# A change to a kernel

A Trainium2 kernel in Tile. Each change is traced through the code before it is run; then its result is given, and at the end why.

## The inputs

From the reference program:

~~~python
D_MODEL = 1024
BATCH = 1
SEQ = 512
DEPTH = 2
A_HEADS = 4
A_DK = 128
A_DV = 128
A_KD = A_HEADS * A_DK
A_WIDTH = A_HEADS * A_DV
A_CHUNK = 64
B_Q_HEADS = 8
B_KV_HEADS = 2
B_HEAD_DIM = 64
B_WIDTH = B_Q_HEADS * B_HEAD_DIM
B_KV_WIDTH = B_KV_HEADS * B_HEAD_DIM
WINDOW = 128
ROPE_DIM = B_HEAD_DIM // 4
ROPE_THETA = 500000.0
AB_IN_WIDTH = 2 * A_KD + 2 * A_WIDTH + B_WIDTH + 2 * B_KV_WIDTH
AB_OUT_WIDTH = A_WIDTH + B_WIDTH
POOL_WINDOWS = (2, 4, 8, 16)
POOL_GROUPS = 4
POOL_GROUP = D_MODEL // POOL_GROUPS
D_FF = 2816
CONV_WIDTH = 3
N_EVEN = (DEPTH + 1) // 2
N_ODD = DEPTH // 2
ALPHA = (2.0 * DEPTH) ** 0.25
BETA = (8.0 * DEPTH) ** -0.25
LN_EPS = 1e-5
RMS_EPS = 1e-6
F32 = jnp.float32
CTX_LEN = 256
GRID_W = 64
N_EVEN_2 = (DEPTH + 1) // 2
N_ODD_2 = DEPTH // 2
N_MOD = 6
EPS = 1e-6
MIX_WIDTH = D_MODEL
FOURIER_WIDTH = MIX_WIDTH // 2
FOURIER_GROUPS = 4
FOURIER_GROUP_DIM = FOURIER_WIDTH // FOURIER_GROUPS
GLA_HEADS = 4
GLA_DV = GLA_VAL_WIDTH // GLA_HEADS
def setup_inputs(seed=0):
    out = dict(first_inputs(seed))
    for name, value in second_inputs(seed + 1).items():
        if name != "x":
            out[name + "_2"] = value
    return out
def setup_inputs(seed=0):
    import zlib
    import numpy as np
    out = dict(_drawn_inputs(seed))
    spreads = {}
    factors = {'hgrn_norm_g': 8.0,
     'attn_sinks': 8.0,
     'pool_scale': 8.0,
     'ffn_conv_b': 8.0,
     'g_norm_mix_2': 3.739,
     'g_norm_ffn_2': 3.175,
     'g_norm_final_2': 2.723,
     'g_gla_out_2': 7.183,
     'g_q_2': 8.0,
     'g_k_2': 8.0,
     'b_ffn_conv_2': 3.739}
    for name, (base, spread) in spreads.items():
        noise = np.random.default_rng([zlib.crc32(name.encode()), seed]).standard_normal(out[name].shape)
        drawn = base * np.exp(spread * noise) if base else spread * noise
        out[name] = __import__('jax').numpy.asarray(drawn.astype(out[name].dtype))
    for name, factor in factors.items():
        out[name] = (out[name] * factor).astype(out[name].dtype)
    return out
~~~

## The kernel

This version passes the check below. Parts that the changes do not touch are left out, as marked.

~~~python
from itertools import chain
from contextlib import ExitStack, contextmanager
import numpy as np
import concourse.bass as bass
import concourse.bacc as bacc
import concourse.tile as tile
from concourse import mybir
F32 = mybir.dt.float32
F32R = mybir.dt.float32r
I32 = mybir.dt.int32
U8 = mybir.dt.uint8
AF = mybir.ActivationFunctionType
ALU = mybir.AluOpType
PSUM = bass.MemoryType.PSUM
P = 128
D = 1024
KD = 8
T = 512
TC = 256
# ... lines 20 to 41 left out
    for pair in range(2):
# ... lines 43 to 46 left out
def constants():
# ... lines 48 to 51 left out
    up = []
    for b in LEVELS:
        pair = (s // (2 * b)) == (t // (2 * b))
# ... lines 55 to 84 left out
    for pair in range(2):
# ... lines 86 to 101 left out
def layout(inp):
# ... lines 103 to 140 left out
    a["g_q"] = vec_layout(g("g_q_2"))[:, 0].copy()
    a["g_k"] = vec_layout(g("g_k_2"))[:, 0].copy()
# ... lines 143 to 150 left out
DEBUG = dict(h0a=(128,8,512),oa=(128,4,512),ob=(128,4,512),h0b=(128,8,512),h1b=(128,8,512))
MARKS = []
NRAW = 3
# ... lines 154 to 160 stand in the diff
    def __init__(self, tc, A):
        self.tc = tc
        self.nc = tc.nc
        self.A = A
        self.n = 0
    def nm(self, s):
        self.n += 1
        return f"{s}_{self.n}"
    def pool(self, es, name, bufs=1, **kw):
        return es.enter_context(self.tc.tile_pool(name=name, bufs=bufs, **kw))
    def t(self, pool, shape, tag, dt=F32, bufs=None):
        kw = {} if bufs is None else {"bufs": bufs}
        return pool.tile(shape, dt, tag=tag, name=self.nm(tag), **kw)
    def ps(self, shape=(P, 512), tag=None):
        if tag is None:
            i = self.turn[self.banks] = self.turn.get(self.banks, -1) + 1
            tag = self.banks[i % len(self.banks)]
        return self.psum.tile(list(shape), F32, tag=tag, bufs=NPS[tag], name=self.nm(tag))
    def mm(self, out, l, r, start, stop, **kw):
        self.last = self.nc.tensor.matmul(out, l, r, start=start, stop=stop, **kw)
        return self.last
# ... lines 182 to 187 left out
    def mark(self, s):
        MARKS.append((int(self.nc.get_next_instruction_name().split("-")[1]), s))
# ... lines 190 to 202 left out
    def setup(self, es):
        nc = self.nc
        self.cp = self.pool(es, "cp")
        self.wp = self.pool(es, "wp")
        self.xp = self.pool(es, "xp")
        self.np = self.pool(es, "np")
        self.psum = self.pool(es, "psum", 1, space=PSUM)
        self.bn = None
        self.turn = {}
        self.banks, self.temp = "abcdef", "nt"
        self.fillers, self.credit, self.gate_ins, self.dmas = [], 0, None, []
        for name, w, v in (("ones", P, 1.0), ("onesD", P, 1.0 / D), ("colD", 1, 1.0 / D), ("col128", 1, 1.0 / P),
                           ("mhalf", 4, -0.5)):
# ... lines 216 to 233 stand in the diff
        self.not_before(self.nc.sync.dma_start(t, src))
        return t
    def not_before(self, dma):
        if self.gate_ins is not None:
            self.tc.add_manual_dep(dma.ins, self.gate_ins.ins.name, NOSYNC, reason="not before")
        return dma
    def slot(self):
        return [self.t(self.wp, [P, 1024], x, F32R, bufs=NW) for x in ("wh", "wl")]
    def half(self, src, nk=KD):
        r = self.raw(src, nk * P)
# ... lines 244 to 246 left out
    def wide(self, src):
# ... lines 248 to 257 left out
    def cvec(self, name):
        cv = self.load(name)
# ... lines 260 to 262 left out
    def mod(self, M, cv, w, bias, i, cols=1, width=1024, bufs=2):
        nc = self.nc
        pool = self.mp
        nu = width // 512
        for o in range(0, D, width):
# ... lines 268 to 282 left out
            for j in range(cols):
                ps = self.ps((P, nu * P), "ss")
                ins = None
                for q in range(4):
                    y = self.mm(ps[32 * q:32 * q + 32, :], self.ones[:, 0:32], accs[j][:, q * nu * P:(q + 1) * nu * P],
                                True, True, skip_group_check=True, tile_position=(0, 32 * q))
                    if ins is not None:
                        self.tc.add_manual_dep(y.ins, ins.ins.name, NOSYNC, reason="side by side")
                    ins = y
                row = self.t(self.np, [P, 2, P], "row")[:, :nu]
                nc.scalar.copy(row, ps.rearrange("p (u c) -> p u c", c=P))
                tp = self.ps((P, nu, P), "ss")
                for u in range(nu):
                    nc.tensor.transpose(tp[:, u, :], row[:, u, :], self.ident)
# ... lines 297 to 303 stand in the diff
            c = next(self.fillers[0], None)
            if c is None:
                self.fillers.pop(0)
            else:
                self.credit -= c
# ... lines 309 to 314 stand in the diff
        nc = self.nc
        b = self.ps((P, nch * P), "ss")
        for c in range(0, nch, 2):
            dg = self.t(self.np, [P, 2, P], "dg", bufs=3)
# ... lines 319 to 321 left out
            self.mm(b[:, c * P:(c + 2) * P], self.ones, dg.rearrange("p c q -> p (c q)"), True, True)
        return b
    def power(self, col, nch):
        r = self.t(self.np, [P, 4], "rc", bufs=2)[:, :nch]
        self.nc.gpsimd.tensor_tensor(out=r, in0=col, in1=self.mhalf[:, :nch], op=ALU.pow)
# ... lines 327 to 334 left out
    def feat_rstd(self, sq, n):
        nch = n // P
# ... lines 337 to 341 left out
    def norm_pool(self):
        with self.tc.tile_pool(name=self.nm("bn"), bufs=1, reuse_waits="tile") as p:
            old, self.bn = self.bn, p
            yield
            self.bn = old
    def norm(self, kind, X, c0, n=256):
        return dict(kind=kind, X=X, c0=c0, n=n, s=None, q=None)
    def shift(self, X, c0, n=256, pe=False):
        nc = self.nc
        x = lambda k: X[:, k, c0:c0 + n]
        with self.tc.tile_pool(name=self.nm("shift"), bufs=1, reuse_waits="tile") as p:
# ... lines 353 to 366 left out
        X, c0, n = st["X"], st["c0"], st["n"]
# ... lines 368 to 380 left out
    def norm_end(self, st):
        nc = self.nc
        X, c0, n = st["X"], st["c0"], st["n"]
        nch = n // P
        cc = self.t(self.np, [P, 4], "cc", bufs=2)
        if st["kind"] == "rms":
            o = self.token_sums([st["q"]], self.colD)
            c = cc[:, :nch]
            nc.vector.tensor_scalar(out=c, in0=o[:, 0], scalar1=EPS, scalar2=None, op0=ALU.add)
            return self.spread(self.power(c, nch), nch)
        o = self.token_sums([st["s"], st["q"]], self.colD)
        m, c = cc[:, :nch], cc[:, 2:2 + nch]
        nc.vector.tensor_copy(m, o[:, 0])
        mb = self.spread(m, nch)
        nc.vector.tensor_tensor(out=c, in0=m, in1=m, op=ALU.mult)
        nc.vector.scalar_tensor_tensor(out=c, in0=o[:, 1], scalar=LN_EPS, in1=c, op0=ALU.add, op1=ALU.subtract)
        rb = self.spread(self.power(c, nch), nch)
        for k in range(KD):
            x = X[:, k, c0:c0 + n]
            nc.vector.tensor_tensor(out=x, in0=x, in1=mb, op=ALU.subtract)
        return rb
    def apply(self, out, X, c0, n, A, B, rs):
        for k in range(KD):
            self.apply1(out, X, k, c0, n, A, B, rs)
# ... lines 405 to 417 left out
    def split(self, oh, ol, src):
        self.nc.scalar.copy(oh, src)
        self.nc.vector.tensor_tensor(out=ol, in0=src, in1=oh.bitcast(F32), op=ALU.subtract)
    def ln_residual(self, X, c0, n, A, B, rs, fast=False):
        nc = self.nc
        if not fast:
            rc = self.t(self.bn, [P, 256], "rs", bufs=2)[:, :n]
            nc.scalar.copy(rc, rs)
        for k in range(KD):
            x = X[:, k, c0:c0 + n]
            if fast:
                nc.vector.scalar_tensor_tensor(out=x, in0=x, scalar=A[:, k:k + 1], in1=rs, op0=ALU.mult, op1=ALU.mult)
                nc.scalar.activation(x, x, AF.Identity, bias=B[:, k:k + 1])
            else:
# ... lines 432 to 439 stand in the diff
    def projT(self, w, h, c0=0, n=T, nk=KD):
        ps = self.ps((P, n))
        self.proj(ps, w, [x[:, :, c0:c0 + n] for x in h], nk)
        return ps
    def projN(self, src, hs, put):
        ws = self.wide(src)
        for c, hl in enumerate(hs):
# ... lines 447 to 449 left out
                    self.mm3(o, [x[:, 4 * j + k, :] for x in hl], [x[:, k, :] for x in ws[j]],
                             j == 0 and k == 0, j == 1 and k == 3)
            put(c, o)
# ... lines 453 to 459 stand in the diff
            for c0 in range(0, n, nh):
                st[c0] = self.norm(kind, X, c0)
            for d in range(KD):
                w = self.half(src[d])
                if d < 6:
                    ps = self.ps((P, n))
                    for k in range(KD):
                        self.mm3(ps, [x[:, k, :] for x in w], cat(k), k == 0, k == KD - 1)
                    self.add_out(X, d, 0, n, ps, gv)
                    for c0 in range(0, n, nh):
# ... lines 470 to 475 stand in the diff
                    for k in range(KD):
                        self.mm3(ps, [x[:, k, :] for x in w], [x[:, c0:c0 + nh] for x in cat(k)], k == 0, k == KD - 1)
# ... lines 478 to 491 stand in the diff
            def up_group(f0, f1, first):
                g = (self.t(gp, [P, gmax, tot], "gH", F32R, bufs=2), self.t(gp, [P, gmax, tot], "gL", F32R, bufs=2))
                f = f0
                if first:
                    nf2 = 2
                    n0 = segs[0][3]
                    ws, pss = [], []
                    for i in range(nf2):
                        ws.append([self.half(up[f0 + i, j]) for j in range(2)])
                        pss.append([self.ps((P, n0)) for _ in range(2)])
                    for c0 in range(0, n0, 256):
                        for i in range(nf2):
                            for j in range(2):
                                self.proj(pss[i][j][:, c0:c0 + 256], ws[i][j], [x[:, :, c0:c0 + 256] for x in segs[0][0]])
# ... lines 506 to 531 left out
            def last_down(gs):
# ... lines 533 to 545 left out
                for h, X, gv, n in segs:
                    nh = min(n, 256)
                    for c0 in range(0, n, nh):
                        st[id(X)][c0] = self.norm(kind, X, c0)
                        for d in range(KD):
# ... lines 551 to 554 left out
                            self.add_out(X, d, c0, nh, ps, gv)
# ... lines 556 to 559 left out
            for i, (f0, f1) in enumerate(groups):
                g = up_group(f0, f1, i == 0)
                if i == 0 and kind == "ln":
                    for c0 in (0, 256):
                        self.shift(segs[0][1], c0)
                if prev and i < len(groups) - nlast + 1:
                    down_group(*prev.pop())
# ... lines 567 to 572 stand in the diff
        nc = self.nc
        cw, cb = self.cw1, self.cb1
        def gate(gp, f, pu, pv, n):
            t = self.t(gp, [P, T], "t", bufs=2)[:, :n]
            nc.scalar.activation(t, pu, AF.Identity, scale=cw[:, l, 2, f:f + 1], bias=cb[:, l, f:f + 1])
            for j, sh in ((1, 1), (0, 2)):
                nc.vector.scalar_tensor_tensor(out=t[:, sh:], in0=pu[:, :n - sh], scalar=cw[:, l, j, f:f + 1],
                                               in1=t[:, sh:], op0=ALU.mult, op1=ALU.add)
            nc.scalar.activation(t, t, AF.Silu)
            nc.vector.tensor_tensor(out=t, in0=t, in1=pv, op=ALU.mult)
            return t
        return gate
    def gate2(self, l):
# ... lines 586 to 593 left out
        def gate(gp, f, pg, pv, n):
            t = self.t(gp, [P, T], "t", bufs=2)[:, :n]
            u = self.t(gp, [P, T], "u", bufs=2)[:, :n]
# ... lines 597 to 601 left out
        return gate
    def head_out(self, y, o, g, sil, n):
        nc = self.nc
        sq = self.nt(n)
        nc.scalar.activation(sq, o, AF.Square)
# ... lines 607 to 614 stand in the diff
        pi = self.t(self.tmp, [P, T], self.temp, I32, bufs=NT[self.temp])
        nc.sync.dma_start(pi, self.A["pos"].rearrange("(o t) -> o t", o=1).broadcast_to([P, T]))
        a, k = self.nt(), self.nt()
# ... lines 618 to 621 left out
        nc.vector.tensor_scalar(out=k, in0=k, scalar1=magic, scalar2=None, op0=ALU.add)
        nc.vector.tensor_scalar(out=k, in0=k, scalar1=-magic, scalar2=None, op0=ALU.add)
# ... lines 624 to 636 left out
    def lower_bounds(self):
# ... lines 638 to 645 left out
        nc.vector.tensor_scalar(out=om, in0=lb, scalar1=-1.0, scalar2=1.0, op0=ALU.mult, op1=ALU.add)
        return lb, om
    def even1(self, h, X, gv, kind, st, extra):
        nc = self.nc
        A = self.A
        win = A["w_in"]
        sl = lambda j: slice(j * T, (j + 1) * T)
# ... lines 653 to 659 stand in the diff
            self.nsinks = self.t(ep, [P, 8], "nsinks")
            nc.sync.dma_start(self.nsinks, A["sinks"].broadcast_to([P, 8]))
            nc.vector.tensor_scalar(out=self.nsinks, in0=self.nsinks, scalar1=-1.0, scalar2=None, op0=ALU.mult)
            v = self.t(ep, [P, 4, T], "v")
            sag = self.t(ep, [P, 4, T], "sag")
            lb, om = self.lb, self.om
            PI, kk, q = [[self.t(ep, [P, T], f"{x}{i}") for i in range(4)] for x in ("PI", "kk", "q")]
            es2 = es.enter_context(ExitStack())
            cp = self.pool(es2, "hgrnc", reuse_waits="tile")
            sp = self.pool(es2, "swa", reuse_waits="tile")
            qr = self.t(sp, [P, 4, T], "qr")
            kp = [[self.t(sp, [P, T], f"kp{a}{b}") for b in range(2)] for a in range(2)]
            vd = self.t(sp, [P, 4, 2, 2, 64], "vd")
            done = set()
            cat = []
# ... lines 675 to 684 left out
            def values(j):
                self.projN(win[8 + 2 * j:10 + 2 * j], hs, lambda c, ps: nc.scalar.copy(v[:, c, j * 256:(j + 1) * 256], ps))
            def projections():
                with ExitStack() as es3:
                    rp = self.pool(es3, "rope", reuse_waits="tile")
                    for hd in (1, 2, 3):
                        if hd == 2:
                            values(1)
                            yield
                        yield from gates(hd)
                        done.add(hd)
                        yield
                    yield from self.swa_inputs(h, rp, qr, kp, vd)
                cat.extend([self.cat_tile("hH", T), self.cat_tile("hL", T)])
                self.mark("swaC")
                yield from self.swa(self.pool(es2, "swas", reuse_waits="tile"), qr, kp, vd, cat[1])
            def heads():
                for hd in range(4):
                    while hd not in done:
                        yield
                    self.mark("hgrnC")
                    yield from self.hgrn_head(cp, hd, PI[hd], kk[hd], q[hd], v, sag[:, hd, :])
            for _ in gates(0):
                pass
            for c0 in (0, 256):
                self.shift(X, c0)
# ... lines 711 to 717 stand in the diff
            self.dump("oa", cat[0][0].bitcast(F32))
            self.dump("ob", cat[1][0].bitcast(F32))
            self.mark("out1")
            ct = lambda k: [x[:, k % 4, :] for x in cat[k // 4]]
            yield from self.outproj(A["w_out"], ct, X, gv, T, kind, st)
    def hgrn_head(self, cp, hd, PI, kk, q, v, sil):
        nc = self.nc
        n = T
        att = self.t(cp, [P, 4, P], "att")
        SE = self.t(cp, [P, n], "SE")
        Qs = [self.t(cp, [P, n], f"lvQ{i}") for i in range(2)]
        Ks = [self.t(cp, [P, n], f"lvK{i}") for i in range(2)]
# ... lines 730 to 820 left out
    def swa(self, sp, qr, kp, vd, catB):
        nc = self.nc
        def weights(blk, g):
            lo = 0 if blk else P
            gs = slice(g * 4, g * 4 + 4)
            nm, rsum, es = [self.t(sp, [P, 8], x, bufs=3)[:, gs] for x in ("nm", "rsum", "es")]
# ... lines 827 to 845 left out
        def values(blk, g, Ps):
            nk = 2 if blk else 1
            pts = []
            for b in range(2 - nk, 2):
                tp = self.ps((P, 4, P))
                for i in range(4):
                    nc.tensor.transpose(tp[:, i, :], Ps[:, i, b * P:(b + 1) * P], self.ident)
                pt = self.nt()
                nc.scalar.copy(pt, tp.rearrange("p a q -> p (a q)"))
                pts.append((blk - 1 + b, pt))
            op = self.ps((P, 4, P))
            for n_, (kb, pt) in enumerate(pts):
                self.mm(op, vd[:, kb, g].rearrange("p a d -> p (a d)"), pt, n_ == 0, n_ == nk - 1)
            for b in range(2):
                ix = (slice(64 * b, 64 * b + 64), slice(2 * g, 2 * g + 2), slice(blk * P, (blk + 1) * P))
                self.split(catB[0][ix], catB[1][ix], op[64 * b:64 * b + 64, b::2, :])
# ... lines 862 to 871 left out
    def first_block(self, X):
        nc = self.nc
        A = self.A
        cv = self.cvec("cv1")
        m1b = self.load("mod1b")
        M = [self.t(self.cp, [P, 1, 48], f"M1_{l}") for l in range(2)]
        mod = lambda l, i, **kw: self.mod(M[l], cv, A["mod1"][l], m1b[:, l], i, 1, **kw)
# ... lines 879 to 884 left out
        with ExitStack() as es0:
            self.mp = self.pool(es0, "mp0", reuse_waits="tile")
# ... lines 887 to 919 left out
        self.mp = self.pool(es0, "mp1", reuse_waits="tile")
        st = {}
        vec = None
        for c0 in self.even1(h, X, m(0, 2), "ln", st, chain(*[mod(0, i, width=512) for i in range(2, 6)])):
            if c0 == 0:
                self.mark("ln0a")
                vec = scaled(0, 0, m(0, 4), m(0, 3))
                h = self.hpair()
            self.ln_mid(h, X, c0, vec, st)
# ... lines 929 to 938 stand in the diff
        for _, c0 in self.ffn(A["up1_0"], A["dn1_0"], [(h, X, m(0, 5), T)], groups, self.gate1(0), "ln", st, 1, *RATES[0]):
            rss.append(self.norm_end(st[id(X)][c0]))
        self.mark("pool")
# ... lines 942 to 945 left out
        st = {c0: self.norm("ln", X, c0) for c0 in (0, 256)}
        with ExitStack() as es:
            es.enter_context(self.norm_pool())
            tp = self.pool(es, "pm", reuse_waits="tile")
# ... lines 950 to 970 left out
            def windows(c0):
                for d in range(KD):
# ... lines 973 to 976 left out
                    for i in range(2):
                        o = i * P
                        first = c + i == 0
                        self.mm(ps[:, o:o + P], zd(c + i), band[:, g, 0 if first else 1, 0:P], True, first)
                        if not first:
                            self.mm(ps[:, o:o + 16], zd(c + i - 1), band[:, g, 1, P:], False, True)
# ... lines 983 to 987 left out
            self.mark("ln1a")
            h = self.hpair()
            self.ln_mid(h, X, 0, vec, st)
            windows(256)
            self.ln_mid(h, X, 256, vec, st)
# ... lines 993 to 999 stand in the diff
        a, b, ga, ba = vec
        rs = self.norm_end(st[c0])
        self.apply(h, X, c0, 256, a, b, rs)
        self.ln_residual(X, c0, 256, ga, ba, rs)
    def rms(self, h, X, c0, A, B, st=None, n=256):
        if st is None:
            st = {c0: self.norm("rms", X, c0)}
            for d in range(KD):
# ... lines 1008 to 1021 stand in the diff
            zH, zL = [x.rearrange("p (k c) -> p k c", c=P) for x in self.slot()]
            nc.gpsimd.memset(zH.bitcast(I32), 0)
# ... lines 1024 to 1026 left out
            nc.scalar.copy(zT, self.projT((zH, zL), h, 0, n))
            q = self.t(gp, [P, 2, n], "q")
            k_ = self.t(gp, [P, 2, n], "k")
            v = self.t(gp, [P, nch, 512], "v")
            sr = self.t(gp, [P, 4, n], "sr")
            pq = [self.t(gp, [P, nch, 2, 2, 64], f"pq{i}") for i in range(2)]
            pz = self.t(gp, [P, nch, P], "pz")
            nc.gpsimd.memset(pz, 0.0)
            cat, fin, done = [], [], set()
# ... lines 1036 to 1038 left out
            def values(j):
                self.projN(win[8 + 2 * j:10 + 2 * j], hs, lambda c, ps: nc.scalar.copy(v[:, c, j * 256:(j + 1) * 256], ps))
                done.add(j)
            def others():
# ... lines 1043 to 1047 left out
                values(1)
                yield
                for g in range(4):
                    pair = g // 2
                    u = self.nt(n)
                    nc.scalar.copy(u, self.projT(self.half(win[g]), h, 0, n))
                    yield
                    ps = self.ps((P, nch, P))
                    for c in range(nch):
                        self.mm(ps[:, c, :], u[:, c * P:(c + 1) * P], self.fd[:, pair, :], True, True)
                    nc.scalar.copy(pq[pair][:, :, :, g % 2, :], ps.rearrange("p c (i m) -> p c i m", i=2))
                    o = 64 + 32 * pair
                    row = 64 * (g % 2) + 32 * pair
# ... lines 1061 to 1067 stand in the diff
                for pair in range(2):
                    even, odd = self.ps((P, hn)), self.ps((P, hn))
                    e64 = self.ps((P, hn)) if pair == 0 else None
                    for c in range(nch):
                        ft = self.four_tab(n, c)
                        for i, o in enumerate((even, odd)):
                            self.mm(o, pq[pair][:, c, i].rearrange("p g m -> p (g m)"), ft[:, i, :], c == 0, c == nch - 1)
                        if pair == 0:
                            self.mm(e64, pz[:, c, :], ft[:, 0, :], c == 0, c == nch - 1)
                        yield
                    if pair == 0:
                        nc.scalar.copy(st64, e64)
                    ab = [self.nt(hn) for _ in range(2)]
                    sb = self.nt(hn)
                    nc.scalar.copy(sb, odd)
                    nc.vector.tensor_tensor(out=ab[0], in0=even, in1=sb, op=ALU.subtract)
                    nc.vector.tensor_tensor(out=ab[1], in0=even, in1=sb, op=ALU.add)
                    for i in range(2):
                        mirrored(2 * pair + i, slice(0, P), ab[i], ab[1 - i], n)
                        yield
                    for r in (32 * pair, 64 + 32 * pair):
                        mirrored(2 * pair + 1, slice(r, r + 1), st64, st64, n)
                    yield
            def mirrored(j, rows, first, second, n):
                hn = n // 2 + 1
                oh, ol = [x[rows, j, :] for x in cat[0]]
                self.split(oh[:, :hn], ol[:, :hn], first[rows, :hn])
                self.split(oh[:, hn:], ol[:, hn:], second[rows, hn - 2:0:-1])
            def heads():
                with ExitStack() as es2:
                    gl = self.pool(es2, self.nm("gla"), reuse_waits="tile")
                    for pr in range(2):
                        while pr not in done:
                            yield
                        self.mark(f"glaC{n}")
# ... lines 1103 to 1115 stand in the diff
        return t
    def gla_pair(self, gp, pr, q, k_, v, zT, sr, n, states, last, fins):
        nc = self.nc
        nch = n // P
        tt = nc.vector.tensor_tensor
        ch = lambda x: x.rearrange("p (c t) -> p c t", t=P)
# ... lines 1122 to 1124 left out
        for d in range(2):
            ps = self.ps((P, n))
            self.mm(ps, self.wgate[:, d, pr * P:(pr + 1) * P], zT, True, True)
            b = self.b_gate[:, d, pr:pr + 1]
            e, a = self.nt(n), self.nt(n)
# ... lines 1130 to 1182 left out
        Ss, fin = [], []
        for d in range(2):
# ... lines 1185 to 1205 left out
            for i, c in enumerate(order):
# ... lines 1207 to 1215 left out
                for hh in range(2):
                    s_ = slice(64 * hh, 64 * hh + 64)
                    src = ps[s_, hh * P:(hh + 1) * P]
# ... lines 1219 to 1241 left out
    def qk(self, dst, ps, g, n, C=None, S=None):
# ... lines 1243 to 1246 left out
        nc.scalar.activation(x, ps, AF.Identity, scale=g)
        rs = self.feat_rstd(sq, n)
        if C is None:
            nc.vector.tensor_tensor(out=dst, in0=x, in1=rs, op=ALU.mult)
            return
        y = self.nt(n)
        nc.vector.tensor_tensor(out=x, in0=x, in1=rs, op=ALU.mult)
# ... lines 1254 to 1256 left out
        nc.vector.tensor_tensor(out=dst, in0=x, in1=y, op=ALU.add)
    def attention(self, h, hc, X, gv, st):
        nc = self.nc
        wq = self.A["w_qkv"]
        NK = TC + T
        sc = float(P) ** -0.5
# ... lines 1263 to 1269 stand in the diff
            q = self.t(ap, [P, 8, T], "q")
            es2 = es.enter_context(ExitStack())
            sp = self.pool(es2, "attn_s", reuse_waits="tile")
            C, S = [x.rearrange("p k t -> p (k t)")[:, :T] for x in self.ctx_tiles()[:2]]
# ... lines 1274 to 1277 left out
            def query(hd):
                self.qk(q[:, hd, :], self.projT(self.half(wq[hd]), h), self.g_q, T, C, S)
                done.add(hd)
            def queries():
                for hd in range(1, 8):
                    query(hd)
                    yield
            def scores():
# ... lines 1286 to 1312 left out
            def values():
                for hd in range(8):
                    while hd not in weights:
                        yield
                    Ps = weights[hd]
                    op = self.ps(tag="ss")
                    for kb in range(6):
                        tp = self.ps((P, 4, P))
                        for b in range(4):
                            nc.tensor.transpose(tp[:, b, :], Ps[b][:, kb * P:(kb + 1) * P], self.ident)
                        pt = self.nt()
                        nc.scalar.copy(pt, tp.rearrange("p b q -> p (b q)"))
                        self.mm(op, v[:, kb, hd // 4 * P:(hd // 4 + 1) * P], pt, kb == 0, kb == 5)
                        if kb % 2:
                            yield
                    nc.scalar.copy(q[:, hd, :], op)
            for j in range(2):
                w = self.half(wq[8 + j])
                self.qk(kT[:, j, TC:], self.projT(w, h), self.g_k, T, C, S)
# ... lines 1332 to 1338 stand in the diff
                self.split(cat[0][:, hd, :], cat[1][:, hd, :], q[:, hd, :])
            self.mark("ao")
            yield from self.outproj(self.A["w_ao"], lambda k: [x[:, k, :] for x in cat], X, gv, T, "rms", st)
# ... lines 1342 to 1348 stand in the diff
            setattr(self, n.removeprefix("k_"), self.load(n))
        self.bmask = self.load_mask("k_bmask")
        self.wgate = self.t(self.cp, [P, 2, 256], "wgate")
        nc.vector.memset(self.wgate, 0.0)
        nc.sync.dma_start(self.wgate[0:16], A["w_gate"])
        m2b = self.load("mod2b")
        cv = self.cvec("cv2")
# ... lines 1356 to 1382 stand in the diff
        with self.norm_pool():
            for c0 in (0, 256):
                self.rms(h, X, c0, ax, m(0, 0, 0))
# ... lines 1386 to 1392 stand in the diff
            self.rms(h, X, c0, ax, m(0, 0, 3), st)
        with ExitStack() as es:
# ... lines 1395 to 1401 stand in the diff
            h2 = hc2 = None
            for Xs, c0 in self.ffn(A["up2_0"], A["dn2_0"], [(h, X, m(0, 0, 5), T), (hc, Xc, m(0, 1, 5), TC)], gr,
                                   self.gate2(0), "rms", st, 1, *RATES[2]):
                if Xs is X:
                    if h2 is None:
                        ax = av(self.g_mix[:, 1], 1, 0, 1)
                        ac = av(self.g_mix[:, 1], 1, 1, 1)
                        h2 = self.hpair()
                    self.rms(h2, X, c0, ax, m(1, 0, 0), st[id(X)])
                else:
                    hc2 = (self.t(p, [P, KD, TC], "hcH", F32R), self.t(p, [P, KD, TC], "hcL", F32R))
                    self.rms(hc2, Xc, 0, ac, m(1, 1, 0), st[id(Xc)])
# ... lines 1414 to 1422 left out
        st = {id(X): {}}
        self.mark("ffn2_1")
        for _, c0 in self.ffn(A["up2_1"], A["dn2_1"], [(h, X, m(1, 0, 5), T)], [(0, 6), (6, 12), (12, 18), (18, 22)],
                              self.gate2(1), "rms", st):
            self.mark("nf")
            rs = self.norm_end(st[id(X)][c0])
# ... lines 1429 to 1438 left out
        X = k.t(k.xp, [P, KD, T], "X")
        k.cp0 = k.cp
        k.cp = k.pool(es, "cp1")
        k.es = es
        k.first_block(X)
        k.second_block(X)
def kernel(**inputs):
# ... lines 1446 to 1448 left out
    A = {n: nc.dram_tensor(n, a.shape, mybir.dt.from_np(a.dtype), kind="ExternalInput").ap() for n, a in arrays.items()}
    A["out"] = nc.dram_tensor("out", (P, KD, T), F32, kind="ExternalOutput").ap()
# ... lines 1451 to 1455 left out
~~~

## The check

Each version is built for the chip and then run in the instruction-level simulator with its race detector on. The run must end, and the outputs must be finite and agree with the reference within bounds. A version can fail by a data race, a semaphore race, a deadlock, NaN or inf, wrong values, a read of memory that it has not written, or a refusal by the build. The simulator fills memory that was never written with NaN and refuses most reads of bytes that still belong to an earlier tile. Tile gives a tile its slot at its first write; tiles of one tag take their slots in the order in which the code first writes them, while other ready work may be reordered; a deadlock over slots is found when the kernel is built. The race detector takes semaphore waits and drains, with what follows from them, as order. Queue order serves between TensorE's matmuls and transposes, except in the row-tile case below; on another engine it does not order a compute instruction's write after an earlier compute instruction's read, whatever the distance. It also counts as data races, when nothing orders them, two engines on one PSUM bank and 32-partition quadrant, reads included; two matmuls from different row tiles of one tiling mode into one bank and quadrant; and two Pool instructions in which different Q7 cores both read or both write the same 16 partitions, the cores being counted from each operand's start partition. A wait on an engine's compute instruction covers its earlier compute instructions. Most reads of SBUF or PSUM bytes last written under another tensor's name are refused, padding included.

## Change 1, to the kernel above

~~~diff
--- before.py
+++ after.py
@@ -154,7 +154,8 @@
 NW = 4
 NT = dict(nt=3, nu=4)
 NEX = 2
-RATES = ((4.2, 10), (3.5, 6), (3.5, 0))
+RATES = ((5.2, 2, "abcdef"), (6, 1, "abcd"), (3.5, 0, "abcdef"))
+SIDE = "ef"
 NPS = dict(a=1, b=1, c=1, d=1, e=1, f=1, ss=2)
 NOSYNC = mybir.DependencyInfo(mybir.DependencyClass.NoSync, mybir.DependencyReason.DATA)
 class K:
@@ -216,18 +217,20 @@
             t = self.t(self.cp, [P, w], name)
             nc.vector.memset(t, v)
             setattr(self, name, t)
-    def nt(self, n=512):
-        return self.t(self.tmp, [P, 512], self.temp, bufs=NT[self.temp])[:, :n]
+    def nt(self, n=T):
+        return self.t(self.tmp, [P, self.nt_size], self.temp, bufs=NT[self.temp])[:, :n]
     def weave(self, *threads):
         live = list(threads)
         old = self.banks, self.temp
         while live:
             for th in list(live):
-                gen, self.banks, self.temp, k = th
+                gen, banks, temp, k = th
                 for _ in range(k):
+                    self.banks, self.temp = banks, temp
                     if next(gen, self) is self:
                         live.remove(th)
                         break
+                    yield 1
         self.banks, self.temp = old
     def raw(self, src, n=1024):
         t = self.t(self.wp, [P, 1024], "raw", bufs=NRAW)[:, :n]
@@ -297,7 +300,12 @@
                 nc.vector.tensor_tensor(out=vw(M[:, j, sl]), in0=tp[:, :, ::32].rearrange("p u q -> p q u"),
                                         in1=vw(bias[:, sl]), op=ALU.add)
             yield cols
+    def in_pool(self, gens):
+        with self.tc.tile_pool(name=self.nm("mp"), bufs=1, reuse_waits="tile") as self.mp:
+            for g in gens:
+                yield from g
     def tick(self, budget, left, ins):
+        banks, self.banks = self.banks, SIDE
         self.gate_ins = ins
         self.credit += budget
         while len(self.fillers) > left and self.credit > 0:
@@ -309,6 +317,7 @@
         self.gate_ins = None
         if len(self.fillers) <= left:
             self.credit = 0
+        self.banks = banks
     def v(self, tag, n=KD):
         return self.t(self.cp, [P, n], self.nm("v" + tag))
     def spread(self, col, nch):
@@ -432,8 +441,8 @@
                 nc.gpsimd.tensor_tensor(out=x, in0=x, in1=rc, op=ALU.mult)
                 nc.gpsimd.tensor_scalar(out=x, in0=x, scalar1=A[:, k:k + 1], scalar2=B[:, k:k + 1], op0=ALU.mult,
                                         op1=ALU.add)
-    def hpair(self, n=T):
-        return (self.t(self.xp, [P, KD, n], "hH", F32R), self.t(self.xp, [P, KD, n], "hL", F32R))
+    def hpair(self, n=T, pool=None):
+        return tuple(self.t(pool or self.xp, [P, KD, n], x, F32R) for x in ("hH", "hL"))
     def proj(self, ps, w, h, nk=KD):
         for k in range(nk):
             self.mm3(ps, [x[:, k, :] for x in w], [x(k) if callable(x) else x[:, k, :] for x in h], k == 0, k == nk - 1)
@@ -453,7 +462,7 @@
     def add_out(self, X, d, c0, n, ps, gv):
         x = X[:, d, c0:c0 + n]
         self.nc.vector.scalar_tensor_tensor(out=x, in0=ps, scalar=gv[:, d:d + 1], in1=x, op0=ALU.mult, op1=ALU.add)
-    def outproj(self, src, cat, X, gv, n, kind, st):
+    def outproj(self, src, cat, X, gv, n, kind, st, side=False):
         with self.norm_pool():
             nh = 256
             todo = []
@@ -470,6 +479,8 @@
                         self.norm_add(st[c0], d)
                 else:
                     todo.append((d, w))
+                if side:
+                    yield None
             for c0 in range(0, n, nh):
                 for d, w in todo:
                     ps = self.ps((P, nh))
@@ -478,14 +489,13 @@
                     self.add_out(X, d, c0, nh, ps, gv)
                     self.norm_add(st[c0], d)
                 yield c0
-    def ffn(self, up, dn, segs, groups, gate, kind, st, nlast=1, rate=0, left=0):
+    def ffn(self, up, dn, segs, groups, gate, kind, st, nlast=1, rate=0, left=0, banks="abcdef"):
         nc = self.nc
         tot = sum(s[3] for s in segs)
         gmax = max(b - a for a, b in groups)
         with ExitStack() as es:
             gp = self.pool(es, self.nm("ffn"), reuse_waits="tile")
-            if self.fillers:
-                self.mp = self.pool(es, self.nm("mp"), reuse_waits="tile")
+            old, self.banks = self.banks, banks
             def finish(f, g, f0, o, n, pu, pv):
                 t = gate(gp, f, pu, pv, n)
                 self.split(g[0][:, f - f0, o:o + n], g[1][:, f - f0, o:o + n], t)
@@ -567,6 +577,7 @@
                 prev.append((f0, f1, g))
             while len(self.fillers) > left:
                 self.tick(1, left, self.last)
+            self.banks = old
             with self.norm_pool():
                 yield from last_down(prev)
     def gate1(self, l):
@@ -607,8 +618,8 @@
         rs = self.feat_rstd(sq, n)
         nc.vector.scalar_tensor_tensor(out=y, in0=sil, scalar=g, in1=rs, op0=ALU.mult, op1=ALU.mult)
         nc.vector.tensor_tensor(out=y, in0=y, in1=o, op=ALU.mult)
-    def cat_tile(self, tag, n):
-        t = self.t(self.xp, [P, 2, 4, n], tag, F32R)
+    def cat_tile(self, tag, n, pool=None):
+        t = self.t(pool or self.xp, [P, 2, 4, n], tag, F32R)
         return t[:, 0], t[:, 1]
     def rope_tables(self, C, S):
         nc = self.nc
@@ -653,7 +664,7 @@
         hs = [[x[:, :, c * P:(c + 1) * P] for x in h] for c in range(4)]
         with ExitStack() as es:
             self.mark("hgrnP")
-            self.tmp = self.pool(es, "tmp", reuse_waits="tile")
+            self.tmp, self.nt_size = self.pool(es, "tmp", reuse_waits="tile"), T
             ep = self.pool(es, "hgrn", reuse_waits="tile")
             for n in ("k_swmask", "k_invf", "k_sgn", "k_perm", "hg_g"):
                 setattr(self, n.removeprefix("k_"), self.load(n, pool=ep))
@@ -711,7 +722,8 @@
             values(0)
             self.mask = self.load_mask("k_mask", ep)
             done.add(0)
-            self.weave((projections(), "abc", "nt", 1), (heads(), "def", "nu", 3), (extra, "abc", "nt", NEX))
+            for _ in self.weave((projections(), "abc", "nt", 1), (heads(), "def", "nu", 3), (extra, "abc", "nt", NEX)):
+                pass
             for hd in range(4):
                 self.split(cat[0][0][:, hd, :], cat[0][1][:, hd, :], q[hd])
             es2.close()
@@ -929,10 +941,10 @@
         es0.close()
         self.gate_ins = None
         groups = [(0, 6), (6, 12), (12, 18), (18, 22)]
+        groups2 = [(i, i + 3) for i in range(0, 18, 3)] + [(18, 20), (20, 22)]
         self.dump("h0b", h[0].bitcast(F32))
         self.cp = self.pool(self.es, "cp2", reuse_waits="tile")
-        self.fillers += [mod(1, i) for i in range(6)]
-        self.second_setup()
+        self.second_setup([mod(1, i) for i in range(6)])
         st = {id(X): {}}
         self.mark("ffn1_0")
         rss = []
@@ -993,7 +1005,7 @@
         self.dump("h1b", h[0].bitcast(F32))
         self.mark("ffn1_1")
         st = {id(X): {}}
-        for _, c0 in self.ffn(A["up1_1"], A["dn1_1"], [(h, X, m(1, 5), T)], groups, self.gate1(1), "ln", st, 1, *RATES[1]):
+        for _, c0 in self.ffn(A["up1_1"], A["dn1_1"], [(h, X, m(1, 5), T)], groups2, self.gate1(1), "ln", st, 2, *RATES[1]):
             rs = self.norm_end(st[id(X)][c0])
             self.ln_residual(X, c0, 256, self.ln_g[:, 1, 1], self.ln_b[:, 1, 1], rs)
     def ln_mid(self, h, X, c0, vec, st):
@@ -1008,14 +1020,14 @@
                 self.norm_add(st[c0], d)
         rs = self.norm_end(st[c0])
         self.apply(h, X, c0, n, A, B, rs)
-    def even2(self, h, X, gv, n, states, last, kind, st):
+    def even2(self, h, hp, X, gv, n, states, last, kind, st, banks, side=False):
         nc = self.nc
         nch = n // P
         win = self.A["w_ei"]
         hs = [[x[:, :, c * P:(c + 1) * P] for x in h] for c in range(nch)]
         with ExitStack() as es:
             self.mark(f"e2P{n}")
-            self.tmp = self.pool(es, self.nm("tmp"), reuse_waits="tile")
+            self.tmp, self.nt_size = self.pool(es, self.nm("tmp"), reuse_waits="tile"), n
             gp = self.pool(es, self.nm("even2"), reuse_waits="tile")
             zr = self.t(gp, [P, KD, 16], "zr")
             nc.sync.dma_start(zr, self.A["w_ez"])
@@ -1061,7 +1073,7 @@
                     nc.vector.tensor_copy(pz[:, :, row], ps[:, :, o])
                     nc.gpsimd.memset(pq[pair][:, :, 1, g % 2, 32 * pair:32 * pair + 1], 0.0)
                     yield
-                cat.extend([self.cat_tile("hL", n), self.cat_tile("hH", n)])
+                cat.extend([self.cat_tile("hL", n, hp), self.cat_tile("hH", n, hp)])
                 self.mark(f"four{n}")
                 hn = n // 2 + 1
                 st64 = self.t(gp, [P, hn], "e64")
@@ -1103,13 +1115,15 @@
                         yield from self.gla_pair(gl, pr, q[:, pr, :], k_[:, pr, :], v, zT, sr, n, states, last, fin)
             keys(0)
             values(0)
-            self.weave((others(), "abc", "nt", 1), (heads(), "def", "nu", 2))
+            for c in self.weave((others(), banks[0], "nt", 1), (heads(), banks[1], "nu", 2)):
+                if side:
+                    yield c
             for hd in range(4):
                 self.split(cat[1][0][:, hd, :], cat[1][1][:, hd, :], sr[:, hd, :])
             self.mark(f"eo{n}")
             ct = lambda k: [x[:, k % 4, :] for x in cat[k // 4]]
-            for c0 in self.outproj(self.A["w_eo"], ct, X, gv, n, kind, st):
-                yield c0, fin
+            for c0 in self.outproj(self.A["w_eo"], ct, X, gv, n, kind, st, side):
+                yield 1 if c0 is None else (c0, fin)
     def four_tab(self, n, c):
         t = self.t(self.wp, [P, 1024], "raw", bufs=NRAW)[:, :n + 2].rearrange("p (i t) -> p i t", i=2)
         self.nc.sync.dma_start(t, self.A[f"k_ft{n}"][:, :, c, :])
@@ -1263,7 +1277,7 @@
         hs = [[x[:, :, c * P:(c + 1) * P] for x in y] for y, n in ((hc, 2), (h, 4)) for c in range(n)]
         with ExitStack() as es:
             self.mark("attnP")
-            self.tmp = self.pool(es, "tmp_a", reuse_waits="tile")
+            self.tmp, self.nt_size = self.pool(es, "tmp_a", reuse_waits="tile"), T
             ap = self.pool(es, "attn", reuse_waits="tile")
             kT = self.t(ap, [P, 2, NK], "kT")
             v = self.t(ap, [P, 6, 256], "v")
@@ -1332,7 +1346,8 @@
                 self.qk(kT[:, j, :TC], self.projT(w, hc, 0, TC), self.g_k, TC)
             query(0)
             self.projN(wq[10:12], hs, lambda c, ps: nc.scalar.copy(v[:, c, :], ps))
-            self.weave((queries(), "ab", "nt", 1), (scores(), "cd", "nu", 4), (values(), "ef", "nu", 3))
+            for _ in self.weave((queries(), "ab", "nt", 1), (scores(), "cd", "nu", 4), (values(), "ef", "nu", 3)):
+                pass
             es2.close()
             cat = self.hpair()
             for hd in range(8):
@@ -1342,7 +1357,7 @@
     def ctx_tiles(self):
         t = self.t(self.cp, [P, KD, TC], "Xc")
         return t[:, 0:2], t[:, 2:4], t
-    def second_setup(self):
+    def second_setup(self, mods):
         nc = self.nc
         A = self.A
         for n in ("k_fd", "cw2", "cb2", "g_mix", "g_ffn", "g_fin", "b_gate", "g_gla", "g_q", "g_k"):
@@ -1356,27 +1371,36 @@
         self.M2 = [self.t(self.cp, [P, 2, 48], f"M2_{l}") for l in range(2)]
         self.Xc = self.ctx_tiles()[2]
         nc.sync.dma_start(self.Xc, A["ctxT"])
-        self.fillers += [self.mod(self.M2[l], cv, A["mod2"][l], m2b[:, l], i, 1 if l and i > 1 else 2)
-                         for l in range(2) for i in range(6)]
+        mod = lambda l, i: self.mod(self.M2[l], cv, A["mod2"][l], m2b[:, l], i, 1 if l and i > 1 else 2)
+        self.fillers += [self.in_pool(mods + [mod(0, i) for i in (1, 0, 2)]),
+                         chain(self.context(), self.in_pool([mod(0, i) for i in (3, 4, 5)])),
+                         self.in_pool([mod(1, i) for i in range(6)])]
+    def av(self, g, l, c, i):
+        o = self.v("A2")
+        self.nc.vector.scalar_tensor_tensor(out=o, in0=self.m2(l, c, i), scalar=1.0, in1=g, op0=ALU.add, op1=ALU.mult)
+        return o
+    def m2(self, l, c, i):
+        return self.M2[l][:, c, i * KD:(i + 1) * KD]
+    def context(self):
+        with ExitStack() as es:
+            self.mark("ctxn")
+            hp = self.pool(es, "hcx", reuse_waits="tile")
+            hc = self.hpair(TC, hp)
+            with self.norm_pool():
+                self.rms(hc, self.Xc, 0, self.av(self.g_mix[:, 0], 0, 1, 1), self.m2(0, 1, 0))
+            yield 1
+            stc = {}
+            for x in self.even2(hc, hp, self.Xc, self.m2(0, 1, 2), TC, None, False, "rms", stc, ("e", "f"), True):
+                if x == 1:
+                    yield 1
+                else:
+                    self.states = x[1]
+                    self.rsc = self.t(self.cp, [P, TC], "rsc")
+                    self.nc.scalar.copy(self.rsc, self.norm_end(stc[0]))
     def second_block(self, X):
         nc = self.nc
         A = self.A
-        M = self.M2
-        Xc = self.Xc
-        m = lambda l, c, i: M[l][:, c, i * KD:(i + 1) * KD]
-        def av(g, l, c, i):
-            o = self.v("A2")
-            nc.vector.scalar_tensor_tensor(out=o, in0=m(l, c, i), scalar=1.0, in1=g, op0=ALU.add, op1=ALU.mult)
-            return o
-        self.mark("ctxn")
-        hc = self.hpair(TC)
-        with self.norm_pool():
-            self.rms(hc, Xc, 0, av(self.g_mix[:, 0], 0, 1, 1), m(0, 1, 0))
-        stc = {}
-        for c0, fin in self.even2(hc, Xc, m(0, 1, 2), TC, None, False, "rms", stc):
-            states = fin
-            rsc = self.t(self.cp, [P, TC], "rsc")
-            nc.scalar.copy(rsc, self.norm_end(stc[0]))
+        Xc, m, av = self.Xc, self.m2, self.av
         self.mark("n20")
         h = self.hpair()
         ax = av(self.g_mix[:, 0], 0, 0, 1)
@@ -1386,7 +1410,7 @@
         st = {}
         ax = av(self.g_ffn[:, 0], 0, 0, 4)
         ac = av(self.g_ffn[:, 0], 0, 1, 4)
-        for c0, _ in self.even2(h, X, m(0, 0, 2), T, states, True, "rms", st):
+        for c0, _ in self.even2(h, None, X, m(0, 0, 2), T, self.states, True, "rms", st, ("abc", "def")):
             if c0 == 0:
                 self.mark("n21")
                 h = self.hpair()
@@ -1395,7 +1419,7 @@
             p = self.pool(es, "hcf", reuse_waits="tile")
             hc = (self.t(p, [P, KD, TC], "hcH", F32R), self.t(p, [P, KD, TC], "hcL", F32R))
             with self.norm_pool():
-                self.apply(hc, Xc, 0, TC, ac, m(0, 1, 3), rsc)
+                self.apply(hc, Xc, 0, TC, ac, m(0, 1, 3), self.rsc)
             gr = [(0, 2), (2, 4)] + [(i, i + 3) for i in range(4, 22, 3)]
             st = {id(X): {}, id(Xc): {}}
             self.mark("ffn2_0")
~~~

### Trace

1. Hunks in order.
- `RATES` gains bank strings and new `left` values 2, 1, 0; `SIDE = "ef"`.
- `nt` is sized by `self.nt_size`; `weave` becomes a generator that resets `banks` and `temp` before each `next`.
- `in_pool` opens an `mp` pool inside a generator; `tick` switches to `SIDE` banks.
- `tick` restores the banks.
- `hpair` takes a pool.
- `outproj` gains `side`, then `yield None` after each d.
- `ffn` drops its `mp` pool and sets `self.banks`; it restores them before `last_down`.
- `cat_tile` takes a pool.
- `even1`: `nt_size = T`; `weave` drained.
- `groups2`; the `mod(1, i)` list goes to `second_setup`.
- `ffn1_1` uses `groups2` with `nlast` 2.
- `even2` gains `hp`, `banks`, `side`; `nt_size = n`; cat tiles come from `hp`; it yields from `weave` and `outproj`.
- `attention`: `nt_size = T`; `weave` drained.
- `second_setup` makes three fillers; `av`, `m2`, `context` are new; the context block leaves `second_block`.
- `self.states` and `self.rsc` replace locals.

2. Which filler runs where? The list holds three entries: F0 = `in_pool(mods + mod(0,1), mod(0,0), mod(0,2))`, F1 = `chain(context, in_pool(mod(0,3..5)))`, F2 = `in_pool(mod(1,0..5))`. `ffn1_0` has `left` 2, and `while len(self.fillers) > left` drains F0. `ffn1_1` has `left` 1 and drains F1. `ffn2_0` has `left` 0 and drains F2. The block-1 vectors `m(1, ·)` are written in F0, ahead of the pooling layer and `ffn1_1`. `context` reads `m2(0,1,1)`, `m2(0,1,0)` and `m2(0,1,2)`, all in F0 with `cols` 2. `m(0,·,3..5)`, `self.states` and `self.rsc` come from F1, before `second_block`. `m(1,·,·)` of `M2` is first read after `last_down` yields in `ffn2_0`, which follows the drain. Every moved read has its writer traced earlier.

3. Does `tick` get numbers? It does `self.credit -= c` and takes `None` as exhaustion. `weave` yields 1, `even2` turns `None` into 1, and `context` consumes the `(c0, fin)` tuple without yielding. With n = 256, `range(0, n, nh)` gives one tuple. `x == 1` on a tuple is False. No type fault arises. With `side` False, `outproj` never yields `None`.

4. Pool lifetimes. `in_pool` opens `mp` at the first tick that reaches it, after `ffn` opened `gp`, and closes it when the generator is exhausted. That happens by the drain loop, before `with self.norm_pool()` and before `gp` closes. `hcx`, `tmp`, `even2`, `gla` and `bn` of `context` also open and close inside `gp`. Pools opened by the main thread meanwhile, such as `shift`, open and close between ticks. One interleave remains: `context` may hold pools when the main `shift` runs after group 0, which still nests. `self.bn` is set by the side `outproj` across `yield None`; the main thread's printed use of it is under its own `norm_pool` after the drain. `shift` lines 353 to 366 are left out.

5. Bank state. Main uses "abcd" in `ffn1_1`. `tick` sets "ef" and restores on exit. The side `weave` starts in a tick, so `old` is ("ef", current `temp`), which is what it restores. `self.temp` stays "nu" or "nt" between ticks, but `gate1` takes `t` from `gp` and does not call `nt`. The first `up_group` holds `nf2` x 2 = 4 tiles: a, b, c, d, exactly four tags. `last_down` runs on the restored six.

6. Can `heads` run on the single tag "f"? Printed: `ps = self.ps((P, n))` per d in `gla_pair`, one live tile at that point. `turn["f"] % 1` is always 0, so every tile there needs the previous one released. Lines 1130 to 1241 are left out.

7. Can `others` run on the single tag "e"? In the g loop, `projT` takes tile 1, and `nc.scalar.copy(u, ...)` is its last reader. `ps = self.ps((P, nch, P))` takes tile 2 and is read by the copy to `pq` and the copy to `pz`. These run one after another, so one slot serves.

8. The Fourier part. `even, odd = self.ps((P, hn)), self.ps((P, hn))` and `e64 = self.ps((P, hn))` for pair 0. In the old code the banks were "abc", three distinct tags. Now `banks[0]` is "e" from `("e", "f")`, `weave` sets `self.banks = "e"` before each `next`, and `tag = self.banks[i % 1]` is "e" for all three. `NPS["e"]` is 1. Here n = 256, nch = 2, hn = 129, so each tile is 516 bytes per partition, padded to a bank.

9. Trips for pair 0.
- c = 0: `mm(even, start=True)` is the first write of `even`, which gets the one slot. `mm(odd, start=True)` is the first write of `odd` and needs that slot. `mm(e64)` comes after it in tag order.
- c = 1: `mm(even, stop=True)`, then `odd`, then `e64`.
Even if the c = 1 matmul into `even` is moved ahead, `even` is released only after all its readers. Those are `tensor_tensor(out=ab[0], in0=even, in1=sb, op=subtract)` and the add for `ab[1]`. Both read `sb`, written by `nc.scalar.copy(sb, odd)`, which needs `odd` complete. So `odd` waits for the slot, the slot waits for the release of `even`, the release waits for `sb`, and `sb` waits for `odd`. The cycle runs through data dependencies and holds in any order. Pair 1 has the same cycle with two tiles. Do left-out lines widen the banks? Lines 1061 to 1067 stand in the diff and set no bank, and lines 1068 to 1070 lead straight to the three calls with no `tag`.

10. Main `even2` keeps ("abc", "def"), three tags for `even`, `odd`, `e64`, so that call is free of the cycle.

11. Shapes. With `nt_size` 256, `nt(hn)` slices 129 of 256 columns and `nt(n)` 256 of 256. `nt()` with default 512 is printed only in `rope_tables`, `swa` and `attention`, where the size is T.

12. SBUF in `ffn1_1`. `gmax` falls from 6 to 3: gH and gL go from 2 x 2 x 6 x 2048 = 48 KiB to 24 KiB. Added per partition: `hcx` 16 KiB, `nt`/`nu` 7 KiB, and q, k, v, sr, pq, pz about 17 KiB, plus the `gla` pool. With `nlast` 2 the groups (18,20) and (20,22) match `bufs=2` for the last pair. The resident total cannot be formed from the printed lines.

13. Slot tags that both threads use while they interleave: "wh"/"wl" (4), "raw" (3). The side `outproj` holds two weight pairs for d = 6, 7 across a yield, leaving two for the main thread's up pair. `zH, zL` is consumed by `projT` at once. Where ticks fall in `up_group` is in left-out lines 506 to 531.

14. Weighing. The slot cycle of step 9 rests wholly on printed lines and is certain on every schedule; a deadlock over slots is found at build time, before any simulation. An SBUF overflow from step 12, or a second cycle on "f" or on the weight slots, is possible but not shown. The version is expected to fail by deadlock on PSUM tag "e" between `even` and `odd` in the context call of `even2`.

Verdict before the run: it deadlocks (chance of passing: 2 in 100).

### Result

The version deadlocked.

~~~text
DeadlockException: Deadlock detected!
Tile Xc_3357_18962 (needed by I-18963, InstDMACopy from kernel.py::1288) is waiting for a slot of tag 'Xc' of pool 'cp2' (bufs=1); all of that tag's slots are held by Xc_652_3079.
Tile e_1684_9022 (needed by I-9027, InstMatmult from kernel.py::181) is waiting for a slot of tag 'e' of pool 'psum' (bufs=1); all of that tag's slots are held by e_1683_9021.
Tile raw_1743_9291 (needed by I-9292, InstDMACopy from kernel.py::1129) is waiting for a slot of tag 'raw' of pool 'wp' (bufs=3); all of that tag's slots are held by raw_1686_9024, raw_1696_9054, raw_1742_9287.
If the tiles on a line above must be live at the same time, raise bufs= for their tag or give some of them another tag.
  line 1475, in kernel: with tile.TileContext(nc, schedule_with_timeline_sim=True) as tc:
~~~

## Trying a fix

Step 9 of the trace found this. The second line is its cycle: `e_1683_9021` is `even`, and `e_1684_9022` is `odd`, waited for by matmul I-9027. The `Xc` and `raw` lines are likely waiters behind it. One bank must hold all three sums; 3 x 129 columns fit.

~~~diff
--- before.py
+++ after.py
@@ -1079,13 +1079,23 @@
                 st64 = self.t(gp, [P, hn], "e64")
                 for pair in range(2):
-                    even, odd = self.ps((P, hn)), self.ps((P, hn))
-                    e64 = self.ps((P, hn)) if pair == 0 else None
-                    for c in range(nch):
-                        ft = self.four_tab(n, c)
-                        for i, o in enumerate((even, odd)):
-                            self.mm(o, pq[pair][:, c, i].rearrange("p g m -> p (g m)"), ft[:, i, :], c == 0, c == nch - 1)
-                        if pair == 0:
-                            self.mm(e64, pz[:, c, :], ft[:, 0, :], c == 0, c == nch - 1)
+                    if n < T:
+                        sums = self.ps((P, 3, hn))
+                        even, odd, e64 = [sums[:, i, :] for i in range(3)]
+                        fts = [self.four_tab(n, c) for c in range(nch)]
+                        for i, o in enumerate((even, odd, e64)[:3 - pair]):
+                            for c in range(nch):
+                                w = pz[:, c, :] if i == 2 else pq[pair][:, c, i].rearrange("p g m -> p (g m)")
+                                self.mm(o, w, fts[c][:, i % 2, :], c == 0, c == nch - 1)
                         yield
+                    else:
+                        even, odd = self.ps((P, hn)), self.ps((P, hn))
+                        e64 = self.ps((P, hn)) if pair == 0 else None
+                        for c in range(nch):
+                            ft = self.four_tab(n, c)
+                            for i, o in enumerate((even, odd)):
+                                self.mm(o, pq[pair][:, c, i].rearrange("p g m -> p (g m)"), ft[:, i, :], c == 0, c == nch - 1)
+                            if pair == 0:
+                                self.mm(e64, pz[:, c, :], ft[:, 0, :], c == 0, c == nch - 1)
+                            yield
                     if pair == 0:
                         nc.scalar.copy(st64, e64)
~~~

The context call now needs one "e" tile per pair, 1548 of 2048 bytes, so no sum waits for another. Each group ends before the next start clears the bank's bits, in TensorE queue order. Two of three `raw` slots are held, without a yield between their loads and last matmuls. SBUF space, the single "f" bank and the weight slots of the side `outproj` rest partly on left-out lines and remain the risk. Chance of passing: 57 in 100.

The patched version passed the check.

The run confirms that the packed tile cures the fault, and that neither the single "f" bank, the weight slots nor SBUF space stops this version; it was not run on a chip. "One bank must hold all three sums" is too strong: the single slot requires only that the release of one sum not depend on a later sum of the same tag. Copying `even` to SBUF before the first matmul into `odd`, with the later readers taking the copy, would break the cycle as well. In the context call the patch gives up one of the two `yield`s that the loop over `c` made for each pair, and it holds two `raw` slots together.

## Why change 1 failed

The rule comes from Tile's slot allocation: a tile keeps its slot until its last reader is done, so two tiles of a tag with one slot cannot be live together. Before the change, "abc" gave these lines three tags. The Trainium skill, "PSUM — Partial Sum Buffer", says that a group's first matmul clears the bank's written-bits but not its data, so finished sums may share a bank with the next group.

On a chip. The build stops while the instructions are being ordered, so no program exists and nothing reaches a chip.

The trace in hindsight. Steps 8 and 9 decided it, and both hold: three tiles on a tag with one slot, and a wait that returns to its start.

Steps 4, 6, 12 and 13 rested on left-out lines: `shift`, the body of `gla_pair`, the resident SBUF total and the tick positions in `up_group`. The patched version leaves `heads` on "f" and changes no SBUF pool and no `bufs`, and it builds and runs. So the possible second faults of step 14 (SBUF overflow, a cycle on "f" or on the weight slots) are absent there. The `raw` and `Xc` waits of the message are gone too, which fits waits that followed from the stall.

To carry over. When a change narrows the PSUM tags that a thread rotates over, count the tiles live together at each `self.ps` site against the remaining slots. Check whether a reader of the first tile needs data from a later tile of the same tag.
